# A change to a kernel

A Trainium2 kernel in raw Bass. Each change is traced through the code before it is run; then its result is given, and at the end why.

## The inputs

From the reference program:

~~~python
D_MODEL = 2048
BATCH = 1
SEQ = 256
DEPTH = 2
GRID_W = 64
CTX_LEN = 256
D_MIX = D_MODEL
SGU_WIDTH = D_MIX // 2
SGU_GROUPS = 8
SGU_GROUP_DIM = SGU_WIDTH // SGU_GROUPS
CHUNK = 128
ATTN_WIDTH = D_MIX - SGU_WIDTH
HEAD_DIM = 128
N_Q_HEADS = ATTN_WIDTH // HEAD_DIM
N_KV_HEADS = 2
KV_WIDTH = N_KV_HEADS * HEAD_DIM
Q_BLOCK = 128
ROPE_THETA = 10000.0
EPS = 1e-6
SPLIT_POINTS = (
    SGU_WIDTH,
    2 * SGU_WIDTH,
    3 * SGU_WIDTH,
    3 * SGU_WIDTH + ATTN_WIDTH,
    3 * SGU_WIDTH + ATTN_WIDTH + KV_WIDTH,
    3 * SGU_WIDTH + ATTN_WIDTH + 2 * KV_WIDTH,
)
KV_START = SPLIT_POINTS[3]
KV_END = SPLIT_POINTS[5]
D_IN = SPLIT_POINTS[5] + ATTN_WIDTH
CHUNK_2 = 64
N_EVEN = (DEPTH + 1) // 2
N_ODD = DEPTH // 2
ROPE_THETA_2 = 500000.0
NORM_EPS = 1e-5
A_HEADS = 8
A_HEAD_DIM = 128
A_ROPE_DIM = A_HEAD_DIM // 4
A_NOPE_DIM = A_HEAD_DIM - A_ROPE_DIM
A_V_DIM = 128
A_WIDTH = A_HEADS * A_V_DIM
A_Q_RANK = 512
A_KV_RANK = 256
IDX_HEADS = 16
IDX_DIM = 64
def setup_inputs(seed=0):
    out = dict(first_inputs(seed))
    for name, value in second_inputs(seed + 1).items():
        if name != "x":
            out[name + "_2"] = value
    return out
def setup_inputs(seed=0):
    import zlib
    import numpy as np
    out = dict(_drawn_inputs(seed))
    spreads = {}
    factors = {'ctx': 2.713,
     'norm_w': 3.719,
     'b_mod': 3.207,
     'b_sgu': 5.991,
     'v_norm_w': 7.041,
     'q_norm_w': 8.0,
     'k_norm_w': 8.0,
     'norm_xattn_2': 8.0,
     'norm_mem_2': 8.0,
     'final_norm_2': 23.643,
     'dsa_cq_norm_2': 3.555,
     'dsa_ckv_norm_2': 8.0,
     'dsa_kidx_norm_2': 3.547,
     'rwkv_w2_2': 3.675,
     'rwkv_a0_2': 3.6,
     'rwkv_k_k_2': 117.491,
     'rwkv_k_a_2': 17.704,
     'rwkv_ln_w_2': 25.082,
     'rwkv_ln_b_2': 28.987,
     's5_lam_re_2': 64.0,
     's5_lam_im_2': 22.176,
     's5_log_dt_2': 25.2,
     's5_b_re_2': 30.728,
     's5_b_im_2': 31.28,
     's5_c_re_2': 30.744,
     's5_c_im_2': 31.008,
     's5_b_glu_2': 200.0,
     'norm_ffn_2': 8.0,
     's5_w_glu_2': 38.224,
     'odd_w_in_2': 8.0,
     'odd_w_out_2': 8.0,
     's5_d_2': 8.0}
    for name, (base, spread) in spreads.items():
        noise = np.random.default_rng([zlib.crc32(name.encode()), seed]).standard_normal(out[name].shape)
        drawn = base * np.exp(spread * noise) if base else spread * noise
        out[name] = jnp.asarray(drawn.astype(out[name].dtype))
    for name, factor in factors.items():
        out[name] = (out[name] * factor).astype(out[name].dtype)
    return out
~~~

## The kernel

This version passes the check below. Parts that the changes do not touch are left out, as marked.

~~~python
from contextlib import ExitStack, contextmanager
from collections import defaultdict
import numpy as np
import concourse.bass as bass
from concourse import mybir
from concourse.alu_op_type import AluOpType as ALU
ACT = mybir.ActivationFunctionType
AX = mybir.AxisListType.X
F32 = mybir.dt.float32
F32R = mybir.dt.float32r
I32 = mybir.dt.int32
P = 128
D = 2048
SEQ = 256
TT = SEQ // P
KT = D // P
CH = 512
RING = 8
# ... lines 19 to 23 left out
B_W, B_H, B_D = 1024, 16, 64
RC = 32
NRC = SEQ // RC
FFN = 8192
S5_STEP = 4
NM = SEQ // S5_STEP
# ... lines 30 to 32 left out
DECAY = float(np.exp(np.float32(-0.5)))
# ... lines 34 to 40 left out
        self.e, self.sem, self.own = e, sem, own
# ... lines 42 to 44 left out
        return v if self.i is None or name not in self.slopes else self.i * self.slopes[name] + v
# ... lines 46 to 48 left out
    def up(self, name=None):
        name = name or self.own
        self.cnt[name] += 1
        self.last = (name, self.cnt[name])
        return 1
# ... lines 54 to 57 left out
    def due(self, name, k=1):
        self.seen[name] += k
        return self.at(name, self.seen[name])
    @contextmanager
    def loop(self, n, slopes):
        before = {k: self.cnt[k] + self.seen[k] for k in slopes}
# ... lines 64 to 79 left out
    def __init__(self, name, w, k, cols, tiles, owner, lead=0, split=True, unroll=False):
        self.name, self.w, self.tiles, self.owner, self.split = name, w, tiles, owner, split
# ... lines 82 to 116 left out
    def flat(self):
        return Pair(*(v.rearrange("p k t -> p (k t)") for v in (self.hi, self.lo, self.raw)))
# ... lines 119 to 125 left out
def two_blocks(nc, I, out):
    ctx = ExitStack()
    with ctx:
        sems = {}
        def sem(name):
            if name not in sems:
                sems[name] = ctx.enter_context(nc.semaphore(name))
            return sems[name]
        def sb(name, shape, dt=F32):
            return ctx.enter_context(nc.sbuf_tensor(name, shape, dt))
        BIG_W = 30720
        def over_big(name, off, n):
            with ExitStack() as place:
                if off:
                    place.enter_context(nc.sbuf_tensor(name + "_before", [P, off], F32))
                return place.enter_context(nc.sbuf_tensor(name, [P, n], F32R))
# ... lines 142 to 188 left out
        tp = [ctx.enter_context(nc.psum_tensor(f"tp{i}", [P, CH], F32)) for i in range(4)]
# ... lines 190 to 194 left out
        t_d = dram("t_d", (NRC, B_H, RC, RC))
        kbv_d = dram("kbv_d", (SEQ, 2, 3, CH))
        o_d = dram("o_d", (SEQ, B_W))
# ... lines 198 to 208 left out
        def view(off, *shape):
            return shaped(big[:, off:off + int(np.prod(shape))], *shape)
# ... lines 211 to 256 left out
        gemms = defaultdict(list)
# ... lines 258 to 268 left out
        for n, (key, buf) in enumerate(SUMS):
# ... lines 270 to 272 left out
            halves = (0, 1) if key[0] == 0 or not m.gate else (key[1] % 2 if key[1] > 8 else 0,)
# ... lines 274 to 324 left out
        flat = lambda a: a.rearrange("r h d -> r (h d)")
# ... lines 326 to 422 left out
        w_ar = view(18720, 8, NRC, 2, RC)
        w_bk = view(22816, 8, NRC, 2, RC)
        w_row = view(0, 5, B_W)
        w_t = view(5120, 3, B_W)
        w_t4 = view(26912, B_W)
# ... lines 428 to 442 stand in the diff
        w_T = view(6144, RC, RC)
        w_tm = view(0, RC, RC)
        w_a = view(0, NRC, 8 * RC)
        w_st = [view(o, 8, B_D) for o in (7168, 6656)]
        w_pc = sb("w_pc", [P, 8, NRC])
# ... lines 448 to 451 left out
        w_o = stage
# ... lines 453 to 481 left out
        tb_q = view(29184, S5_STEP, 2, PAIRS)
        tb_d = view(29696, 2, 32)
        tb_m = view(29760, S5_STEP)
# ... lines 485 to 490 stand in the diff
        score_tp, out_tp, act_at = [], [], []
        UP_BLOCKS = CH // P
        s5_banks = []
        o_banks = []
# ... lines 495 to 499 left out
        def _(sp):
# ... lines 501 to 509 left out
            for st in ORDER:
                for g in gemms[st]:
                    for c, s in g.seq:
# ... lines 513 to 517 left out
                        for _ in g.extra.get((c, s), ()):
                            summed += 1
                            free_at.append(("mod_summed", summed))
                    full += g.n * g.tiles
                    per = g.body * g.slots
                    def plain(c0, c1):
# ... lines 524 to 529 stand in the diff
                                load(h, h.cols[hc], hs, q % RING)
                                q += 1
                    first = g.lead + (g.body if g.turns else 0)
                    plain(0, first)
                    if g.turns:
                        with sp.Fori(0, g.turns - 1) as i:
                            for j in range(per):
                                name, v = free_at[q + j - RING]
                                slope = free_at[q + j - RING + per][1] - v if g.turns > 2 else 0
                                sp.wait_ge(sem(name), i * slope + v if slope else v)
# ... lines 540 to 543 left out
            for t in range(TT):
                for h in range(2):
                    cs = slice(h * D // 2, (h + 1) * D // 2)
                    sp.wait_ge(sem("y_ready"), 2 * t + h + 1)
                    sp.dma_start(out[0, t * P:(t + 1) * P, cs], xn2[:, t, cs]).then_inc(sem("y_out"), 16)
            sp.wait_ge(sem("y_out"), 16 * 2 * TT)
        @block.gpsimd
        def _(pool):
            L = Eng(pool, sem, "pool_step")
            def dma(dst, src, name):
                with nc.allow_non_contiguous_dma(reason="small constant"):
                    pool.dma_start(dst, src).then_inc(sem(name), 16)
# ... lines 556 to 662 left out
            for t in range(TT):
# ... lines 664 to 667 left out
                for j, src in ((1, w_t4), (0, hb[:, t, K0:K0 + B_W]), (2, hb[:, t, V0:V0 + B_W])):
                    by_half = src.rearrange("p (h o d) -> p o h d", o=2, d=B_D)
                    for o in range(2):
                        dma(kbv_d[t * P:(t + 1) * P, o, j].rearrange("s (h d) -> s h d", d=B_D), by_half[:, o],
                            "a_out0" if j == 1 and t == 0 else "kbv_out")
            pool.wait_ge(sem("rows_done"), L.due("rows_done"))
            for c in range(NRC):
                pool.wait_ge(sem("a_ready"), L.due("a_ready"))
                for o in range(2):
                    dma(a_d[c].rearrange("(h o) s t -> o s h t", o=2)[o],
                        w_a[64 * o:64 * o + RC, c].rearrange("p (h t) -> p h t", t=RC), f"a_out{c % 2}")
            for j in range(2):
                pool.wait_ge(sem(f"a_out{j}"), 16 * NRC + (0 if j else 32))
# ... lines 681 to 716 stand in the diff
            for l in range(2):
                if l == 0:
                    pool.wait_ge(sem("mem_free"), L.due("mem_free"))
                    for j in range(2):
                        pool.wait_ge(sem(f"kv_out{j}"), 16 * 4)
                else:
# ... lines 723 to 735 left out
                    pool.wait_ge(sem("gemm_full"), groups_done(gemms["odd"][0]))
# ... lines 737 to 746 left out
        def _(pe):
# ... lines 748 to 752 left out
            def begin(owner):
                g = len(owners)
                if g >= 4:
                    pe.wait_ge(sem(owners[g - 4][0]), owners[g - 4][1])
                given[owner] += 1
                owners.append((owner, given[owner]))
                return acc[g % 4]
# ... lines 760 to 783 left out
            def gemm(g, lhs, hook=None, parts=False, late=None, between=None, each=None, apart=None):
# ... lines 785 to 790 left out
                def chunk(c, i, j0, s0, slots=range(g.slots)):
# ... lines 792 to 929 left out
            def reduce_sum(m):
# ... lines 931 to 936 left out
                else:
                    _, bank = tp_bank("tp_free")
# ... lines 939 to 992 left out
            def s5_table_t(q):
# ... lines 994 to 996 left out
                for n in range(8):
                    for z in range(2):
                        for x in range(2):
                            for g in range(2):
                                o = x ^ g
                                rows, r = slice(64 * g, 64 * g + 64), 2 * n + o
# ... lines 1003 to 1087 left out
                        mm.then_inc(sem("unit_full"), E.up("unit_full"))
# ... lines 1089 to 1122 left out
            def even():
# ... lines 1124 to 1147 left out
                            .then_inc(sem("unit_full"), E.up("unit_full"))
# ... lines 1149 to 1153 left out
                    mm.then_inc(sem("unit_full"), E.up("unit_full"))
# ... lines 1155 to 1173 left out
            def rwkv():
                pe.wait_ge(sem("w2_in"), 16 * 4)
                for t in range(TT):
# ... lines 1177 to 1183 left out
                                            start=True, stop=True).then_inc(sem("unit_full"), E.up("unit_full"))
# ... lines 1185 to 1191 left out
                            .then_inc(sem("unit_full"), E.up("unit_full"))
# ... lines 1193 to 1196 left out
                    mm.then_inc(sem("unit_full"), E.up("unit_full"))
# ... lines 1198 to 1202 left out
                pe.wait_ge(sem("tp_free"), tp_given["tp_free"])
                def heads(owner, products, rows_out=RC, at=0):
                    banks = [begin(owner) for _ in range(2)]
                    for hp in range(8):
                        for o in range(2):
                            terms = products(hp, o)
                            n = terms[0][1].free_size()
                            for j, (lt, rhs) in enumerate(terms):
                                mm = pe.matmul(banks[o][64 * o + at:64 * o + at + rows_out, hp * n:(hp + 1) * n], lt, rhs,
                                               start=(j == 0), stop=(j == len(terms) - 1))
                            if hp == 7:
                                mm.then_inc(sem("unit_full"), E.up("unit_full"))
                ks = [slice(0, 64), slice(64, 128)]
                for t in range(TT):
                    turn([hb[:, t, GL0:GL0 + P], hb[:, t, GL0 + P:GL0 + 160]])
                for c in range(NRC):
# ... lines 1219 to 1228 stand in the diff
                    for hp in range(8):
                        for o in range(2):
                            mm = pe.matmul(bank[64 * o:64 * o + 64, hp * B_D:(hp + 1) * B_D], lhs(hp, o), rhs(hp), start=True, stop=True)
                    return mm
                def within(c):
                    by_halves(begin("dve_free"), lambda hp, a: flat(w_b2[:, hp, a]), lambda hp: flat(w_ar[:, hp, c])) \
                        .then_inc(sem("unit_full"), E.up("unit_full"))
                pe.wait_ge(sem("rwkv_in"), 16 * 5)
                for t in range(TT):
                    pe.wait_ge(sem("lora_t"), E.due("lora_t"))
                    at = 2 - 2 * t
                    for half in range(2):
# ... lines 1241 to 1243 left out
                        pe.matmul(bank[:, :], w_lt[0:32, at + 1, :], w_g2[1][0:32, cs], start=False, stop=True) \
                            .then_inc(sem("unit_full"), E.up("unit_full"))
# ... lines 1246 to 1249 left out
                    for t in range(TT):
                        mem_kv(1, c, t)
                def z_begin(c):
# ... lines 1253 to 1260 stand in the diff
                for c in range(NRC):
                    G, v, old = w_G[c % 2], w_v[c % 2], w_st[c % 2]
# ... lines 1263 to 1279 stand in the diff
                        within(c + 1)
                    pe.wait_ge(sem("zu_ready"), E.due("zu_ready"))
# ... lines 1282 to 1289 stand in the diff
            def turned_block(g, bank, c, s, n, parts=False):
                pe.wait_ge(sem("w_lo"), g.w0 + g.seq.index((c, s)) + 1)
                if parts and KS * s % 4 == 0 and n == 0:
                    pe.wait_ge(sem("feat_part"), E.due("feat_part"))
                slot = g.group(c, s)[0] % RING
# ... lines 1295 to 1305 left out
            def xat(l):
# ... lines 1307 to 1309 left out
                heads = range(4)
# ... lines 1311 to 1432 left out
            def odd():
# ... lines 1434 to 1447 left out
                def turn_u(c):
                    pe.wait_ge(sem("u_ready_s5"), E.due("u_ready_s5"))
                    by_g = [tp_bank("act_tp") for _ in range(2)]
                    for n in range(8):
                        for g, (i, bank) in enumerate(by_g):
                            rows = slice(NM * g, NM * g + NM)
# ... lines 1454 to 1458 left out
                def drive(c):
                    pe.wait_ge(sem("ut_ready"), E.due("ut_ready"))
                    for n0 in (0, 4):
                        by_half = [tp_bank("act_tp") for _ in range(2)]
                        for n in range(4):
                            for z in range(2):
                                for x in range(2):
                                    for o in range(2):
                                        g = x ^ o
                                        rows, at = slice(64 * o, 64 * o + 64), (2 * n + z) * NM
# ... lines 1469 to 1479 left out
                def taps(j):
# ... lines 1481 to 1488 left out
                    for x in range(2):
                        for o in range(2):
                            rows, to = slice(64 * o, 64 * o + 64), slice(64 * x, 64 * x + 64)
                            pe.matmul(banks[2 * j + o][to, :], s_h[rows, 0].rearrange("p z r -> p (z r)")[:, 0:NM],
                                      s_ut[rows, 8 * j:8 * j + 4].rearrange("p n g m -> p (n g m)"), start=True, stop=False)
                    for n in range(8):
                        for x in range(2):
                            for o in range(2):
                                g, rows, to = x ^ o, slice(64 * o, 64 * o + 64), slice(64 * x, 64 * x + 64)
# ... lines 1498 to 1509 left out
                def read_out(j):
                    for n in range(8):
                        for z in range(2):
                            for x in range(2):
                                for g in (x, 1 - x):
                                    o = g ^ x
                                    r, rows, to = 2 * n + o, slice(64 * g, 64 * g + 64), slice(64 * x, 64 * x + 64)
                                    mm = pe.matmul(outs[2 * j + o][to, n], s_h[rows, :, z, 16 * j + r], s_C[j][rows, :, z, r, :],
                                                   start=False, stop=(n == 7 and z == 1))
                    mm.then_inc(sem("y_full"), E.up("y_full"))
# ... lines 1520 to 1562 left out
        def _(act):
            E = Eng(act, sem, "act_step")
# ... lines 1565 to 1568 left out
            def take(name):
                nonlocal g_n
                act.wait_ge(sem(name), E.due(name))
                g_n += 1
                return acc[(g_n - 1) % 4][:, :]
            def skip(name, k):
                nonlocal g_n
                E.seen[name] += k
                g_n += k
# ... lines 1578 to 1648 left out
                    .then_inc(sem("act_free"), E.up("act_free"))
# ... lines 1650 to 1657 left out
                    f(junk(t), src(t), ACT.Square, accum_out=stat[:, t:t + 1]).then_inc(sem("act_step"), E.up())
# ... lines 1659 to 1663 left out
                act.wait_ge(sem("act_step"), E.cnt["act_step"])
# ... lines 1665 to 1667 left out
                        .then_inc(sem("act_step"), E.up())
# ... lines 1669 to 1685 left out
                        .then_inc(sem("act_step"), E.up())
# ... lines 1687 to 1706 left out
                                    accum_out=att_s[:, 2 + s:3 + s]).then_inc(sem("act_free"), E.up("act_free"))
# ... lines 1708 to 1724 left out
                act.nop().then_inc(sem("act_free"), E.up("act_free"))
# ... lines 1726 to 1738 left out
            f(silu_c[:, :, 0], cond[:, 0:KT], ACT.Silu).then_inc(sem("act_step"), E.up())
# ... lines 1740 to 1743 left out
            f(s_lam[:, 3], s_lam[:, 3], ACT.Exp).then_inc(sem("act_step"), E.up())
            f(s_lam[:, 5], s_lam[:, 5], ACT.Sin).then_inc(sem("act_step"), E.up())
# ... lines 1746 to 1751 left out
                act.wait_ge(sem("act_step"), E.cnt["act_step"])
                act.wait_ge(sem("act_tp"), E.cnt["act_tp"])
# ... lines 1754 to 1763 left out
                        f(mod_s[:, n % 2], bank, ACT.Copy).then_inc(sem("act_free"), E.up("act_free"))
# ... lines 1765 to 1785 left out
                        f(kvb[:, t], bank, ACT.Copy).then_inc(sem("act_free"), E.up("act_free"))
# ... lines 1787 to 1790 left out
                            .then_inc(sem("act_free"), E.up("act_free"))
# ... lines 1792 to 1798 left out
                    f(junk, src, ACT.Square, accum_out=stat[:, 76 + t:77 + t]).then_inc(sem("act_step"), E.up())
# ... lines 1800 to 1808 left out
                act.wait_ge(sem("act_step"), E.cnt["act_step"])
# ... lines 1810 to 1824 left out
                        f(dst[:, i0:i0 + 8], bank, ACT.Copy, scale=-1.0 if z == 3 else 1.0).then_inc(sem("act_tp"), E.up("act_tp"))
# ... lines 1826 to 1832 left out
                        .then_inc(sem("act_tp"), E.up("act_tp"))
# ... lines 1834 to 1843 left out
                        act.wait_ge(sem("act_step"), E.cnt["act_step"] - 1)
                    f(junk[:, t % 2], x4_b1[:, t], ACT.Square, accum_out=stat[:, t:t + 1]).then_inc(sem("act_step"), E.up())
# ... lines 1846 to 1849 left out
                f(trig[:, 0, :], angle[:, 0, 0:48], ACT.Sin).then_inc(sem("act_step"), E.up())
# ... lines 1851 to 1871 left out
                    act.wait_ge(sem("act_step"), E.cnt["act_step"])
# ... lines 1873 to 1875 left out
                            .then_inc(sem("act_step"), E.up())
# ... lines 1877 to 1882 left out
                        act.wait_ge(sem("act_step"), E.cnt["act_step"])
                        f(stat[:, 20:24], stat[:, 4 * t:4 * t + 4], ACT.Copy, accum_out=stat[:, 16 + t:17 + t]).then_inc(sem("act_step"), E.up())
# ... lines 1885 to 1911 left out
            def block1(l):
# ... lines 1913 to 1928 left out
                def to_mix(c, cs, t, bank):
                    n0 = c * CH
                    if c < 2:
                        f(mix[:, t, n0:n0 + CH], bank, ACT.Gelu_apprx_tanh).then_inc(sem("act_free"), E.up("act_free"))
                    elif c < 4:
                        f(vb[:, t, n0 - 1024:n0 - 1024 + CH], bank, ACT.Gelu_apprx_tanh) \
                            .then_inc(sem("act_free"), E.up("act_free"))
# ... lines 1936 to 1938 left out
                        f(stage[:, za[0] % 2], bank, ACT.Silu).then_inc(sem("act_free"), E.up("act_free"))
# ... lines 1940 to 1942 left out
                    elif l == 0:
# ... lines 1944 to 1950 left out
                        f(q, bank, ACT.Copy).then_inc(sem("act_free"), E.up("act_free"))
# ... lines 1952 to 1955 left out
                        heads = slice(4 * (c - 6), 4 * (c - 5))
                        by_tile = lambda v: v[:, 32:64].rearrange("p (t h) -> p t h", h=8)[:, :, heads]
                        for u in range(4):
                            act.wait_ge(sem("act_step"), E.cnt["act_step"])
# ... lines 1960 to 1962 left out
                                    .then_inc(sem("act_step"), E.up())
                        act.wait_ge(E.last_sem(), E.last_count())
                        f(by_tile(stat2), by_tile(stat), ACT.Sqrt, bias=eps[:, 0:1], scale=1.0 / HD).then_inc(sem("act_step"), E.up())
# ... lines 1966 to 1969 left out
                        f(qb[:, t, n0 - 3072:n0 - 3072 + CH], bank, ACT.Copy).then_inc(sem("act_free"), E.up("act_free"))
# ... lines 1971 to 1985 left out
                skip("unit_full", 2 * g_out.tiles)
# ... lines 1987 to 1992 left out
            def even():
# ... lines 1994 to 1997 left out
                    f(hb[:, t, cs], bank, ACT.Copy, scale=rstd[:, t:t + 1]).then_inc(sem("act_free"), E.up("act_free"))
# ... lines 1999 to 2005 left out
                    .then_inc(sem("act_free"), E.up("act_free")))
# ... lines 2007 to 2009 left out
                    .then_inc(sem("act_free"), E.up("act_free")))
# ... lines 2011 to 2015 left out
                    f(slots[n % 4], bank, ACT.Relu).then_inc(sem("act_free"), E.up("act_free"))
# ... lines 2017 to 2019 left out
                    f(d_kt[:, h, :], take("unit_full")[:, 0:SEQ], ACT.Copy).then_inc(sem("act_free"), E.up("act_free"))
                act.wait_ge(E.last_sem(), E.last_count())
                for h in range(8):
                    f(d_kt[0:32, h, :], d_krt[0:32, :], ACT.Copy).then_inc(sem("act_step"), E.up())
# ... lines 2024 to 2028 left out
                    .then_inc(sem("act_free"), E.up("act_free")))
# ... lines 2030 to 2035 left out
                        .then_inc(sem("act_step"), E.up())
# ... lines 2037 to 2041 left out
                for t in range(TT):
                    skip("unit_full", 4)
                    act.wait_ge(sem("pre_sig"), E.due("pre_sig"))
                    f(w_t[:, 0], w_t[:, 0], ACT.Sigmoid).then_inc(sem("act_step"), E.up())
# ... lines 2046 to 2056 left out
                            .then_inc(sem("act_free"), E.up("act_free"))
                    f(w_pc[:, :, t * 4:t * 4 + 4], banks[2][:, 0:32].rearrange("p (h c) -> p h c", c=4), ACT.Exp,
                            scale=-DECAY).then_inc(sem("act_free"), E.up("act_free"))
                    f(w_t[:, 0], w_t[:, 0], ACT.Exp, scale=-DECAY).then_inc(sem("eexc_ready"), E.up("eexc_ready"))
# ... lines 2061 to 2063 left out
                def spread(dst, src):
                    for o in range(2):
                        f(dst(o), src(o), ACT.Copy).then_inc(sem("act_step"), E.up())
                def spread_done(name):
                    act.wait_ge(sem("act_step"), E.cnt["act_step"])
                    act.nop().then_inc(sem(name), E.count(name))
# ... lines 2070 to 2076 stand in the diff
                skip("unit_full", 2 * NRC)
                act.wait_ge(sem("kbv_out"), E.due("kbv_out", 16 * (6 * TT - 2)))
                for t in range(TT):
                    for half in range(2):
                        f(hb[:, t, K0 + half * CH:K0 + (half + 1) * CH], take("unit_full")[:, :], ACT.Copy) \
                            .then_inc(sem("act_free"), E.up("act_free"))
                act.wait_ge(E.last_sem(), E.last_count())
                act.nop().then_inc(sem("gate_ready"), E.count("gate_ready"))
                skip("unit_full", 1)
                mem_kv(1, 0, 0)
                mem_kv(1, 0, 1)
# ... lines 2088 to 2094 stand in the diff
                for c in range(NRC):
                    round_hi(g_out.q0 + c)
                    if c < NRC - 1:
                        act.wait_ge(sem("z_full"), E.due("z_full"))
                        spread(lambda o: w_a2[ks[o], :, o], lambda o: w_ar[ks[o], :, c + 1, 0])
                        spread_done("bd_ready")
                        skip("unit_full", 1)
                        act.wait_ge(sem("unit_full"), E.seen["unit_full"])
                        spread_t(c + 1)
                        spread(lambda o: w_r2[ks[o], :, o], lambda o: w_ar[ks[o], :, c + 1, 1])
                        spread_done("bd_ready")
                        skip("unit_full", 1)
                        if c < NRC - 2:
                            act.wait_ge(sem("unit_full"), E.seen["unit_full"])
                            spread_b(c + 2)
                            spread_done("bd_ready")
                        skip("unit_full", 1)
# ... lines 2112 to 2120 stand in the diff
                root(B_H)
                root(2 * B_H, B_H)
                for s, k in ((0, 8), (1, 12)):
                    round_hi(g_out.q0 + s + RING)
                    hi_direct(feat_e, TT, (k,))
                stream_to_x(g_out, x4, feat, done=2)
            def xat(l):
                g_q, g_o = gemms[f"xat{l}"]
                def weights(*slots):
                    for s in slots:
                        round_hi(g_q.group(0, s)[0] + RING)
                def k_turned():
                    for t in range(TT):
                        f(xa_kt[:, :, t * P:(t + 1) * P], take_turn()[:, :].rearrange("p (k t) -> p k t", t=P), ACT.Copy) \
                            .then_inc(sem("act_tp"), E.up("act_tp"))
                def q_low(n):
                    f(stage[:, n % 2, 0:SEQ], take("gemm_full")[:, SEQ:], ACT.Copy).then_inc(sem("sq_ready"), E.up("sq_ready"))
# ... lines 2138 to 2207 left out
            def odd():
                g_in, g_glu, g_out = gemms["odd"]
                def u_out(c, cs, t, bank):
                    for la in range(2):
                        rows = slice(64 * la, 64 * la + 64)
# ... lines 2213 to 2218 left out
                        act.wait_ge(sem("act_step"), E.cnt["act_step"])
# ... lines 2220 to 2224 left out
                            .then_inc(sem("act_tp"), E.up("act_tp"))
# ... lines 2226 to 2233 left out
                                .then_inc(sem("act_tp"), E.up("act_tp"))
                    act.wait_ge(E.last_sem(), E.last_count())
                    act.nop().then_inc(sem("bu_ready"), E.count("bu_ready"))
                def s5_each(c, s):
                    if c == 0 and s == 5:
                        bank = take_turn()
                        for la in range(2):
                            for t in range(TT):
                                rows = slice(64 * la + 32 * t, 64 * la + 32 * t + 32)
# ... lines 2243 to 2277 left out
                def y_out(j):
# ... lines 2279 to 2281 left out
                    for o in range(2):
# ... lines 2283 to 2285 left out
                        for g in range(2):
                            rows = slice(64 * (g ^ o), 64 * (g ^ o) + 64)
# ... lines 2288 to 2331 left out
        def _(dve):
            E = Eng(dve, sem, "dve_step")
            g_n, t_n = 0, 0
            def take(name):
                nonlocal g_n
                dve.wait_ge(sem(name), E.due(name))
                g_n += 1
                return acc[(g_n - 1) % 4][:, :]
            def skip(name, k):
                nonlocal g_n
                E.seen[name] += k
                g_n += k
# ... lines 2344 to 2349 left out
            def ts(out, a, s1, s2, op0, op1=None):
                return dve.tensor_scalar(out, a, s1, s2, op0, op1) if op1 is not None else dve.tensor_scalar(out, a, s1, s2, op0)
# ... lines 2352 to 2355 left out
            def blocks(v, d):
                return v.rearrange("p (h d) -> p h d", d=d)
# ... lines 2358 to 3028 left out
            def even():
# ... lines 3030 to 3199 left out
            def rwkv(g_out):
                dve.wait_ge(sem("w2_in"), E.due("w2_in", 16 * 4))
                for t in range(TT):
# ... lines 3203 to 3258 left out
                    for dst, j in ((w_ar, 0), (w_ar, 1), (w_bk, 1), (w_bk, 0)):
                        for h in range(2):
                            bank = turned()[:, :].rearrange("p (h c t) -> p h c t", h=4, t=RC)
                            dve.tensor_copy(dst[:, h * 4:h * 4 + 4, t * 4:t * 4 + 4, j, :], bank) \
                                .then_inc(sem("tp_free"), E.up("tp_free"))
                for t in range(TT):
                    bank, at = turned(), 2 - 2 * t
                    dve.tensor_copy(w_lt[:, at], bank[:, 0:P]).then_inc(sem("dve_step"), E.up())
                    dve.tensor_copy(w_lt[0:32, at + 1], bank[0:32, P:2 * P]).then_inc(sem("tp_free"), E.up("tp_free"))
# ... lines 3268 to 3272 left out
                for c in range(NRC):
                    for o in range(2):
                        rs = slice(64 * o, 64 * o + RC)
                        bank = take("unit_full")
                        tt(blocks(w_a[rs, c], RC), blocks(bank[rs, 0:8 * RC], RC), over(mask32[rs, 0:RC], 8), ALU.mult) \
# ... lines 3278 to 3284 stand in the diff
                dve.wait_ge(E.last_sem(), E.last_count())
                dve.nop().then_inc(sem("a_ready"), E.count("a_ready"))
                for o in range(2):
                    ts(w_mask[:, :, o], mask32[:, :].rearrange("p (j t) -> p j t", j=2), w_odd[:, o:o + 1], None, ALU.mult) \
                        .then_inc(sem("dve_step"), E.up())
                dve.wait_ge(E.last_sem(), E.last_count())
                low, high = slice(0, 2 * RC), slice(2 * RC, 4 * RC)
                def within(c):
                    bank = take("unit_full").rearrange("p (h a t) -> p h a t", a=2, t=RC)
                    for a, rs in ((0, low), (1, slice(0, P))):
                        shape = [rs.stop, 8, 2, RC]
                        tt(w_G[c % 2][rs, a], bank[rs, :, a].unsqueeze(2).to_broadcast(shape),
                           w_mask[rs, a].unsqueeze(1).to_broadcast(shape), ALU.mult) \
                            .then_inc(sem("dve_free" if a else "dve_step"), E.up("dve_free" if a else "dve_step"))
# ... lines 3299 to 3350 left out
                def ln_var(t):
                    o, m = ln_rows(t)
                    dve.tensor_reduce(m, blocks(w_sq, B_D), AX, ALU.add).then_inc(sem("dve_step"), E.up())
                    after()
                    ts(m, m, 1.0 / B_D, 64e-5, ALU.mult, ALU.add).then_inc(sem("ms_ready"), E.up("ms_ready"))
                def ln_scaled(t):
# ... lines 3357 to 3361 left out
                    tt(blocks(o, B_D), blocks(o, B_D), along(sd, B_D), ALU.mult).then_inc(sem("dve_step"), E.up())
# ... lines 3363 to 3370 left out
                    after()
                nonlocal t_n
                aside = [None, lambda: bonus(0), lambda: bonus_bias(0), lambda: bonus(1), lambda: bonus_bias(1),
# ... lines 3374 to 3380 stand in the diff
                    if aside[c]:
                        aside[c]()
                    ts(w_v[c % 2][high].rearrange("p h d -> p (h d)"), take("unit_full")[high, :], -1.0, None, ALU.mult) \
                        .then_inc(sem("dve_free"), E.up("dve_free"))
                    dve.wait_ge(E.last_sem(), E.last_count())
                    dve.nop().then_inc(sem("zu_ready"), E.count("zu_ready"))
                    if c < NRC - 1:
                        within(c + 1)
                        old, new = (w.rearrange("p h d -> p (h d)") for w in (w_st[c % 2], w_st[(c + 1) % 2]))
                        bank = take("unit_full")
                        if c == 0:
                            dve.tensor_copy(new, bank).then_inc(sem("dve_free"), E.up("dve_free"))
                        else:
                            tt(new, old, bank, ALU.add).then_inc(sem("dve_free"), E.up("dve_free"))
                        dve.wait_ge(E.last_sem(), E.last_count())
                        new = w_st[(c + 1) % 2]
                        tt(new, new, along(w_pc[:, :, c], B_D), ALU.mult).then_inc(sem("dve_step"), E.up())
# ... lines 3398 to 3507 left out
            def odd():
# ... lines 3509 to 3564 left out
                def low(c, s):
# ... lines 3566 to 3707 left out
~~~

## The check

Each version is built for the chip and then run in the instruction-level simulator with its race detector on. The run must end, and the outputs must be finite and agree with the reference within bounds. A version can fail by a data race, a semaphore race, a deadlock, NaN or inf, wrong values, a read of memory that it has not written, or a refusal by the build. The simulator fills memory that was never written with NaN and refuses most reads of bytes that still belong to an earlier tile.

## Change 1, to the kernel above

~~~diff
--- before.py
+++ after.py
@@ -428,15 +428,15 @@
         w_lt = view(27936, 4, P)
         w_w2 = view(28960, B_W)
         w_g2 = [v.rearrange("p a b -> p (a b)") for v in (prob[:, :, :], mod_s[:, :, :])]
-        w_tt = view(0, 64, RC)
+        w_tt = view(0, NRC, 4, RC)
         w_v = [view(2048 + 512 * i, 8, B_D) for i in range(2)]
         w_kb2 = [view(3072 + 1024 * i, 8, 2, B_D) for i in range(2)]
         w_G = [view(o, 2, 8, 2, RC) for o in (26912, 5120)]
-        w_z = view(27936, CH)
+        w_z = view(27936, CH // 2)
         w_a2 = view(28448, 8, 2, RC)
         w_r2 = view(28960, 8, 2, RC)
         w_b2 = view(29472, 8, 2, 2, RC)
-        w_t2 = view(7680, 8, 2, RC)
+        w_t2 = view(7680, 4, 2, RC)
         w_mask = hb[:, 0, WL0:WL0 + 4 * RC].rearrange("p (j o t) -> p j o t", j=2, o=2)
         w_odd = att_s[:, 14:16]
         w_A = view(5120, RC, RC)
@@ -485,6 +485,15 @@
         tb_d16 = view(29768, 16)
         tb_dd = view(29792, 8, 16)
         tb_l2 = view(29920, 2, 2, PAIRS)
+        def chunk_in(queue, c):
+            with nc.allow_non_contiguous_dma(reason="rows of two heads"):
+                for o in range(2):
+                    src = kbv_d[c * RC:(c + 1) * RC, o]
+                    for j, row0 in ((0, RC * o), (1, 2 * RC + RC * o)):
+                        queue.dma_start(w_kb2[c % 2][row0:row0 + RC, :, o], src[:, j].rearrange("s (h d) -> s h d", d=B_D)) \
+                            .then_inc(sem(f"kbv_in{c % 2}"), 16)
+                    queue.dma_start(w_v[c % 2][RC * o:RC * o + RC].rearrange("p h d -> p (h d)"), src[:, 2]) \
+                        .then_inc(sem(f"kbv_in{c % 2}"), 16)
         act_turns = []
         mix_turns = []
         up_turns = []
@@ -524,6 +533,10 @@
                         nonlocal q
                         for c, s in g.seq[c0 * g.slots:c1 * g.slots]:
                             for h, hc, hs in (uses[u] for u in g.group(c, s)):
+                                if q == gemms["even"][-1].q0 + RING:
+                                    for chunk in range(NRC - 2):
+                                        sp.wait_ge(sem("y_full"), chunk + 1)
+                                        chunk_in(sp, chunk + 2)
                                 if q >= RING:
                                     name, v = free_at[q - RING]
                                     sp.wait_ge(sem(name), v)
@@ -681,36 +694,31 @@
             dma(w_A.rearrange("p s t -> p (s t)"), a_d.rearrange("c h s t -> (c h) (s t)"), "dve_load")
             pool.wait_ge(sem("kbv_out"), 16 * (6 * TT - 2))
             pool.wait_ge(sem("a_ready"), L.due("a_ready"))
-            by_unit = t_d.rearrange("c h s t -> (c h) s t").rearrange("(u o) s t -> o s u t", o=2)
-            def chunk_in(c):
-                for o in range(2):
-                    src = kbv_d[c * RC:(c + 1) * RC, o]
-                    for j, row0 in ((0, RC * o), (1, 2 * RC + RC * o)):
-                        dma(w_kb2[c % 2][row0:row0 + RC, :, o], src[:, j].rearrange("s (h d) -> s h d", d=B_D), f"kbv_in{c % 2}")
-                    dma(w_v[c % 2][RC * o:RC * o + RC].rearrange("p h d -> p (h d)"), src[:, 2], f"kbv_in{c % 2}")
-            chunk_in(0)
-            chunk_in(1)
+            by_unit = t_d.rearrange("c (g e o) s t -> e o s (c g) t", e=2, o=2)
+            chunk_in(pool, 0)
+            chunk_in(pool, 1)
             pool.wait_ge(sem("solved"), L.due("solved"))
             dma(t_d.rearrange("c h s t -> (c h) (s t)"), w_T.rearrange("p s t -> p (s t)"), "td1_out_t_out")
             pool.wait_ge(sem("td1_out_t_out"), 48)
-            for o in range(2):
-                dma(w_tt[RC * o:RC * o + RC], by_unit[o], "rwkv_in")
+            for e in range(2):
+                for o in range(2):
+                    dma(w_tt[64 * e + RC * o:64 * e + RC * o + RC].rearrange("p c g t -> p (c g) t"), by_unit[e, o], "rwkv_in")
             for j in range(2):
                 pool.wait_ge(sem(f"kv_out{j}"), 16 * 4)
                 dma(w_lnb[j], row(I["rwkv_ln_b_2"][0, j * CH:(j + 1) * CH], CH), "dve_load")
             for c in range(NRC):
                 pool.wait_ge(sem("o_ready"), L.due("o_ready"))
-                for o in range(2):
-                    dma(o_d[c * RC:(c + 1) * RC].rearrange("s (h o d) -> o s h d", o=2, d=B_D)[o],
-                        w_o[RC * o:RC * o + RC, c % 2].rearrange("p (h d) -> p h d", d=B_D), f"o_out{c % 2}")
-                if c + 2 < NRC:
-                    chunk_in(c + 2)
+                for e in range(2):
+                    for o in range(2):
+                        row0 = 64 * e + RC * o
+                        dma(o_d[c * RC:(c + 1) * RC].rearrange("s (g e o d) -> e o s g d", e=2, o=2, d=B_D)[e, o],
+                            w_o[row0:row0 + RC, c % 2, 0:CH // 2].rearrange("p (g d) -> p g d", d=B_D), f"o_out{c % 2}")
                 if c == NRC - 2:
                     dma(w_ln, row(I["rwkv_ln_w_2"][0], B_W), "dve_load")
                 if c == NRC // 2 or c == NRC - 1:
                     t = c // (NRC - 1)
                     for j in range(2):
-                        pool.wait_ge(sem(f"o_out{j}"), 32 * len(range(j, c + 1, 2)))
+                        pool.wait_ge(sem(f"o_out{j}"), 64 * len(range(j, c + 1, 2)))
                     dma(hb[:, t, R0:R0 + B_W], o_d[t * P:(t + 1) * P], f"o_in{t}")
             pool.wait_ge(sem("rwkv_done"), L.due("rwkv_done"))
             dma(x4, x_d.rearrange("(t p) d -> p t d", p=P), "dve_load")
@@ -1219,10 +1227,11 @@
                     heads("dve_free", lambda hp, o: [(w_bk[ks[o], hp, c, 1, :], w_ar[ks[o], hp, c, 0, :])])
                     turn_mem((2 * c,))
                 low, high = slice(0, 2 * RC), slice(2 * RC, 4 * RC)
-                def by_pair(bank, rows, lhs, rhs, start=range(8), stop=range(8)):
+                halves = (low, high)
+                def by_half_rows(bank, lhs, rhs, start=(0, 1), stop=(6, 7)):
                     for hp in range(8):
-                        r = rhs(hp)
-                        mm = pe.matmul(bank[rows, hp * B_D:hp * B_D + r.free_size()], lhs(hp), r, start=hp in start, stop=hp in stop)
+                        e, g = hp % 2, hp // 2
+                        mm = pe.matmul(bank[halves[e], g * B_D:(g + 1) * B_D], lhs(hp), rhs(hp), start=hp in start, stop=hp in stop)
                     return mm
                 flat = lambda v: v.rearrange("p a b -> p (a b)") if len(v.shape) == 3 else v.rearrange("p a b c -> p (a b c)")
                 def by_halves(bank, lhs, rhs):
@@ -1253,8 +1262,8 @@
                     pe.wait_ge(sem(f"kbv_in{c % 2}"), 96 * (c // 2 + 1))
                     pe.wait_ge(sem("G_ready"), E.due("G_ready"))
                     bank = tp_bank("tp_free")[1]
-                    mm = by_pair(bank, low, lambda hp: flat(w_G[c % 2][low, 0, hp]), lambda hp: w_v[c % 2][low, hp],
-                                 start=range(1), stop=() if c else range(7, 8))
+                    mm = by_half_rows(bank, lambda hp: flat(w_G[c % 2][low, 0, hp]), lambda hp: w_v[c % 2][low, hp],
+                                      stop=() if c else (6, 7))
                     return bank, mm
                 z_bank, mm = z_begin(0)
                 mm.then_inc(sem("z_full"), E.up("z_full"))
@@ -1263,17 +1272,20 @@
                     if c:
                         pe.wait_ge(sem("st_ready"), E.due("st_ready"))
                         pe.wait_ge(sem("bd_ready"), E.due("bd_ready"))
-                        by_pair(z_bank, low, lambda hp: flat(w_a2[:, hp]), lambda hp: old[:, hp], start=(), stop=range(7, 8)) \
+                        by_half_rows(z_bank, lambda hp: flat(w_a2[:, hp]), lambda hp: old[:, hp], start=()) \
                             .then_inc(sem("z_full"), E.up("z_full"))
                     pe.wait_ge(sem("bd_ready"), E.due("bd_ready", 1 if c else 2))
                     n, o_bank = tp_bank("act_tp")
                     o_banks.append(n)
                     if c:
-                        by_pair(o_bank, low, lambda hp: flat(w_r2[:, hp]), lambda hp: old[:, hp],
-                                start=range(1), stop=())
+                        by_half_rows(o_bank, lambda hp: flat(w_r2[:, hp]), lambda hp: old[:, hp], stop=())
                     pe.wait_ge(sem("zu_ready"), E.due("zu_ready"))
-                    by_pair(begin("dve_free"), high, lambda hp: flat(w_t2[low, hp]), lambda hp: w_z[low, hp * B_D:(hp + 1) * B_D]) \
-                        .then_inc(sem("unit_full"), E.up("unit_full"))
+                    u_bank = begin("dve_free")
+                    for hp in range(8):
+                        e, g = hp % 2, hp // 2
+                        mm = pe.matmul(u_bank[high, hp * B_D:(hp + 1) * B_D], flat(w_t2[halves[e], g]), w_z[halves[e], g * B_D:(g + 1) * B_D],
+                                       start=True, stop=True)
+                    mm.then_inc(sem("unit_full"), E.up("unit_full"))
                     if c < NRC - 1:
                         if c:
                             pe.wait_ge(sem("bd_ready"), E.due("bd_ready"))
@@ -1282,8 +1294,7 @@
                     if c < NRC - 1:
                         by_halves(begin("dve_free"), lambda hp, o: w_kb2[c % 2][:, hp, o, :], lambda hp: v[:, hp]) \
                             .then_inc(sem("unit_full"), E.up("unit_full"))
-                    by_pair(o_bank, low, lambda hp: flat(G[:, 1, hp]), lambda hp: v[:, hp], start=() if c else range(1),
-                            stop=range(7, 8)) \
+                    by_half_rows(o_bank, lambda hp: flat(G[:, 1, hp]), lambda hp: v[:, hp], start=() if c else (0, 1)) \
                         .then_inc(sem("y_full"), E.up("y_full"))
                     if c < NRC - 1:
                         z_bank, _ = z_begin(c + 1)
@@ -2070,7 +2081,8 @@
                 def spread_b(c):
                     spread(lambda o: w_b2[ks[o], :, :, o], lambda o: w_bk[ks[o], :, c])
                 def spread_t(c):
-                    spread(lambda o: w_t2[RC * o:RC * o + RC, :, o], lambda o: w_tt[RC * o:RC * o + RC, 8 * c:8 * c + 8])
+                    for o in range(2):
+                        f(w_t2[:, :, o], w_tt[:, c], ACT.Copy, scale=w_odd[:, o:o + 1]).then_inc(sem("act_step"), E.up())
                 act.wait_ge(sem("a_ready"), E.due("a_ready", NRC + 1))
                 spread_b(0)
                 spread_done("bd_ready")
@@ -2088,7 +2100,7 @@
                 mem_kv(1, 1, 0)
                 spread_b(1)
                 spread_done("bd_ready")
-                act.wait_ge(sem("rwkv_in"), 16 * 7)
+                act.wait_ge(sem("rwkv_in"), 16 * 9)
                 spread_t(0)
                 spread_done("bd_ready")
                 mem_kv(1, 1, 1)
@@ -2112,9 +2124,9 @@
                     else:
                         skip("unit_full", 1)
                     if c >= 2:
-                        act.wait_ge(sem(f"o_out{c % 2}"), E.due(f"o_out{c % 2}", 32))
+                        act.wait_ge(sem(f"o_out{c % 2}"), E.due(f"o_out{c % 2}", 64))
                     act.wait_ge(sem("y_full"), E.due("y_full"))
-                    f(w_o[0:2 * RC, c % 2], tp[o_banks[c]][0:2 * RC, :], ACT.Copy).then_inc(sem("act_tp"), E.up("act_tp"))
+                    f(w_o[:, c % 2, 0:CH // 2], tp[o_banks[c]][:, 0:CH // 2], ACT.Copy).then_inc(sem("act_tp"), E.up("act_tp"))
                     act.wait_ge(E.last_sem(), E.last_count())
                     act.nop().then_inc(sem("o_ready"), E.count("o_ready"))
                 hi_direct(feat_e, TT, (0, 4))
@@ -3278,7 +3290,7 @@
                             .then_inc(sem("dve_free"), E.up("dve_free"))
                     dve.wait_ge(E.last_sem(), E.last_count())
                     dve.nop().then_inc(sem("a_ready"), E.count("a_ready"))
-                for v in (view(28448, 2048), view(2048, 3072), view(7680, CH)):
+                for v in (view(28448, 2048), view(2048, 3072)):
                     dve.memset(v, 0.0).then_inc(sem("dve_step"), E.up())
                 for o in range(2):
                     tt(w_odd[:, o:o + 1], ind[:, o:o + 1], ind[:, 2 + o:3 + o], ALU.add).then_inc(sem("dve_step"), E.up())
@@ -3374,7 +3386,7 @@
                          None, lambda: ln_mean(0), lambda: ln_center(0)]
                 for c in range(NRC):
                     dve.wait_ge(sem("z_full"), E.due("z_full"))
-                    dve.tensor_copy(w_z[low], tp[t_n % 4][low, :]).then_inc(sem("tp_free"), E.up("tp_free"))
+                    dve.tensor_copy(w_z, tp[t_n % 4][:, 0:CH // 2]).then_inc(sem("tp_free"), E.up("tp_free"))
                     t_n += 2
                     dve.wait_ge(E.last_sem(), E.last_count())
                     dve.nop().then_inc(sem("zu_ready"), E.count("zu_ready"))
~~~

### Trace

1. The hunks, in order.
- Views: `w_tt` becomes [128, 8, 4, 32]; `w_z` 256 columns at 27936; `w_t2` [128, 4, 2, 32] at 7680.
- `chunk_in(queue, c)` becomes shared: six DMAs into `w_kb2[c % 2]` and `w_v[c % 2]` on `kbv_in{c % 2}`.
- SP `plain`: waits on `y_full`, loads chunks 2 to 7.
- Pool: new `by_unit`; four `w_tt` loads on `rwkv_in`; four `o_d` stores per chunk on `o_out`, waits of 64; `chunk_in(c + 2)` removed.
- PE: `by_half_rows` puts `hp` on partitions `halves[hp % 2]`, columns `64 * (hp // 2)`, in `z_bank` and `o_bank`; a new `u_bank` loop signals `unit_full`.
- ACT: `spread_t` scales by `w_odd`; `rwkv_in` wait 16 * 9; `o_out` wait 64; `w_o` copy on 128 partitions.
- DVE: the memset of `view(7680, CH)` is dropped; the `w_z` copy covers 128 partitions by 256.

2. Semaphore counts. `rwkv_in`: PE waits 16 * 5 for earlier loads; five plus four is nine, matching `16 * 9`. The `w_tt` loads follow `solved`, unchanged in place. `o_out`: four DMAs of 16 per chunk give 64. Pool at c = 4 waits 64 * 3 for j = 0 (chunks 0, 2, 4) and 64 * 2 for j = 1; at c = 7, 256 for both. ACT at c = 2 waits 64, at c = 4 128, each before the next store of that parity can issue, since that store needs `o_ready`. `kbv_in`: 96 per chunk, as `96 * (c // 2 + 1)` expects.

3. May SP overwrite `w_v[c % 2]` and `w_kb2[c % 2]` early? Chunk c + 2 loads after `y_full >= c + 1`, raised by the last `o_bank` matmul of chunk c. The PE reads of both buffers in chunk c (`z_begin(c)`, `by_halves`, the `o_bank` group) precede it, and the Trainium skill, page TensorE: Matmul & The Clock Gate, states that matmuls complete in program order. The DVE write to `w_v[c % 2][high]` precedes `zu_ready`, which PE waits on before those matmuls. The source `kbv_d` is covered by the chain `kbv_out` and `a_out0`, pool's `chunk_in(pool, 0)`, `kbv_in0`, PE. Chunk 2's increments on `kbv_in0` come after PE passed its wait of 96. The literal `chunk + 1` assumes no earlier `y_full` increment; the other printed one is in `odd`, and the stage order is left out.

4. Can SP block the weight stream? SP stops before group `q0 + 8` until `y_full` reaches 6. That group refills the slot of `q0`, freed only by `g_out`, which follows `rwkv`. ACT's `round_hi(g_out.q0 + c)` for c = 0 to 7 needs groups `q0` to `q0 + 7`, already issued. PE's `z_begin(c + 2)` waits for a load that needs only `y_full` c + 1, given a trip earlier. No cycle appears. Whether that q falls inside `plain` or in the `Fori` part depends on `g.lead` and `g.turns`, which are left out.

5. Layouts. Head h = 4g + 2e + o in `(g e o)` and hp = h // 2 = 2g + e, so e = hp % 2 and g = hp // 2, as in the PE code. In `c (g e o) s t`, g steps 4096 elements and c steps 16384, so `(c g)` merges. `w_tt` rows 64e + 32o hold head (g, e, o). `w_odd[:, o]` is `ind[:, o] + ind[:, 2 + o]`; `ind` is left out, but `w_odd` already masks `w_mask` by o. `spread_t` writes both o slices on all 128 partitions, so every byte of `w_t2` is written and the dropped memset is not needed. Its input `w_tt[:, c]` is fully written by the four loads, and `w_odd` is written before the last `a_ready`, which ACT awaits with `NRC + 1`. The `o_d` store uses the same `(g e o d)` split, rows 64e + 32o, 256 columns.

6. Written-bits in `z_bank` and `o_bank`. `start=(0, 1)`: hp = 0 clears the bank on partitions 0 to 63, hp = 1 on 64 to 127. The Trainium skill, page PSUM — Partial Sum Buffer, states that a first matmul clears only the quadrants it writes. So hp = 1 leaves hp = 0 alone, hp = 2 to 7 overwrite fresh columns, and the later `start=()` pass accumulates. For c = 0 the final `o_bank` group starts with (0, 1); for c > 0 the `w_r2` group does. The DVE and ACT copies read 128 partitions by 256 columns, all written. Within each group the operands start at the same partition for every hp (`low`, or all 128 rows), so only the column tile changes.

7. The `u_bank` loop. Operands are `flat(w_t2[halves[e], g])` and `w_z[halves[e], ...]`, both [64, 64] and starting at the same partition, which is legal.
- hp = 0: operands at partition 0, output `u_bank[high, 0:64]`.
- hp = 1: operands at partition 64, output `u_bank[high, 64:128]`.
- hp = 4: partition 0, columns 256:320.
- hp = 7: partition 64, columns 448:512.
The row tile comes from where the operands start, so it alternates 0, 64, 0, 64. The output stays on partitions 64 to 127 of one 2 KiB bank. Does anything separate neighbours? The only semaphore is `mm.then_inc(sem("unit_full"), ...)` after the loop, and no wait stands inside it. The Trainium skill, page PSUM — Partial Sum Buffer, says that different row tiles may not access one bank at once, that software must synchronise them, and that two such writes into one bank and quadrant raised the collision error at four or more columns. Here each writes 64 columns into quadrants 2 and 3. Disjoint columns do not help, and program order does not keep row-tiled matmuls from overlapping. The removed call read `low` for all hp, one row tile. Where `heads` alternates rows, it splits banks: it uses `banks[o]` with `ks[o]`. The conflict is present at c = 0 and on every chunk.

8. Remaining places. `w_z` is read after `zu_ready`, raised after the DVE copy completes. The rewrite of `w_t2` in `spread_t(c + 1)` follows `act.wait_ge(sem("unit_full"), E.seen["unit_full"])`, which covers the `u_bank` matmuls. All views shrink, so space cannot grow. The SP loads cast nothing if `kbv_d` has the dtype of the views, which is left out.

9. Weighing. Counts, layouts and accumulation flags agree, and the move of `chunk_in` to SP is ordered by `y_full`, with the placement of its trigger resting on lines left out. The one fault shown by printed lines is in step 7: unsynchronised TensorE writes from two row tiles into the same bank and quadrants, met in the first chunk on every schedule, before any SP chunk load. The forecast is a PSUM bank conflict reported as a data race.

Verdict before the run: it fails with a data race (chance of passing: 17 in 100).

### Result

The version failed with a data race.

~~~text
PsumBankConflict: PSUM bank conflict (core 0): PE WRITE(acc1) and the earlier PE WRITE(acc1) both use PSUM bank 1, partitions 64-95, and nothing orders them: the earlier instruction is PE instruction #7382 and engine PE is only synchronized with PE instructions through #7381. PSUM collision: two Tensor Engine matmuls from different row tiles (stationary operands at SBUF partitions 0 and 64, tiling mode 64x64) write the same PSUM bank quadrant (partitions 64-127 and 64-127) without ordering. The PE array runs different row tiles of one tiling mode concurrently; on trn2 this is NRT error 1004 (PSUM_COLLISION) at 4 or more fp32 columns per matmul and silently wrong sums at 1-2 columns.
Prior Instruction I-11553 :  PE Matmult wait:S[act_free]>=197 out=[dt.float32@acc1_set+32768:[[512, 64], [1, 64]]] in=[dt.float32@big_set+27936:[[30720, 64], [1, 64]], dt.float32@big_set+7680:[[30720, 64], [1, 64]]] start_tensor_calc=True stop_tensor_calc=True tile_size=(64, 64) tile_position=(0, 64) 
Current Instruction I-11554 :  PE Matmult out=[dt.float32@acc1_set+32832:[[512, 64], [1, 64]]] in=[dt.float32@big_set+1994016:[[30720, 64], [1, 64]], dt.float32@big_set+1973760:[[30720, 64], [1, 64]]] start_tensor_calc=True stop_tensor_calc=True tile_size=(64, 64) tile_position=(64, 64) 
~~~

## Trying a fix

Step 7 found it. Instruction I-11553 is `hp = 0`, reading `big` at 7680 from partition 0; I-11554 is `hp = 1`, reading from partition 64. Both write partitions 64-127 of `acc1`. A repair must order the two row tiles; grouping by `e` needs one PE wait, and `z_full` can count it.

~~~diff
--- before.py
+++ after.py
@@ -1282,8 +1282,12 @@
                     pe.wait_ge(sem("zu_ready"), E.due("zu_ready"))
                     u_bank = begin("dve_free")
-                    for hp in range(8):
-                        e, g = hp % 2, hp // 2
-                        mm = pe.matmul(u_bank[high, hp * B_D:(hp + 1) * B_D], flat(w_t2[halves[e], g]), w_z[halves[e], g * B_D:(g + 1) * B_D],
-                                       start=True, stop=True)
+                    for e in range(2):
+                        for g in range(4):
+                            hp = 2 * g + e
+                            mm = pe.matmul(u_bank[high, hp * B_D:(hp + 1) * B_D], flat(w_t2[halves[e], g]), w_z[halves[e], g * B_D:(g + 1) * B_D],
+                                           start=True, stop=True)
+                        if e == 0:
+                            mm.then_inc(sem("z_full"), E.up("z_full"))
+                            pe.wait_ge(sem("z_full"), E.cnt["z_full"])
                     mm.then_inc(sem("unit_full"), E.up("unit_full"))
                     if c < NRC - 1:
@@ -2108,5 +2112,5 @@
                     round_hi(g_out.q0 + c)
                     if c < NRC - 1:
-                        act.wait_ge(sem("z_full"), E.due("z_full"))
+                        act.wait_ge(sem("z_full"), E.due("z_full", 2 if c else 1))
                         spread(lambda o: w_a2[ks[o], :, o], lambda o: w_ar[ks[o], :, c + 1, 0])
                         spread_done("bd_ready")
@@ -3386,5 +3390,5 @@
                          None, lambda: ln_mean(0), lambda: ln_center(0)]
                 for c in range(NRC):
-                    dve.wait_ge(sem("z_full"), E.due("z_full"))
+                    dve.wait_ge(sem("z_full"), E.due("z_full", 2 if c else 1))
                     dve.tensor_copy(w_z, tp[t_n % 4][:, 0:CH // 2]).then_inc(sem("tp_free"), E.up("tp_free"))
                     t_n += 2
~~~

PE finishes the four products of `e = 0` before it starts those of `e = 1`, so the two row tiles never overlap in `u_bank`. The finished z of chunk c is now count 2c + 1 of `z_full` and the half mark 2c + 2; ACT and DVE wait for 2c + 1. A left-out user of `z_full` would break the counts. The SP trigger, whose place in the weight stream rests on left-out lines, may still hide a deadlock. Chance of passing: 69 in 100.

The patched version stopped with an error in the simulator.

~~~text
RuntimeError: Attempt to update semaphore #112 kbv_in0 but it's being used by a software dma
~~~

### A second try, on top of the first

The PSUM fault is gone; one that it hid shows. `kbv_in0` was updated while a software DMA uses it: `chunk_in(pool, 0)` raises it from GpSimd, then `chunk_in(sp, 2)` from Sync, which generates descriptors in hardware. Chunks 1 and 3 do the same to `kbv_in1`. The `queue` argument of the change set this off. This repair separates the two kinds, and without a new semaphore, since the build had none left for one. Pool's `o_out{c % 2}` serves chunks 0 and 1: six DMAs of 16 raise it to 96, and the first `o_d` store of that parity comes only after PE's wait, by way of `y_full` and `o_ready`. The later `o_out` waits then grow by 96, and chunk c from 2 on needs 96 * (c // 2) on `kbv_in{c % 2}`.

~~~diff
--- before.py
+++ after.py
@@ -490,9 +490,10 @@
                 for o in range(2):
                     src = kbv_d[c * RC:(c + 1) * RC, o]
+                    landed = sem(f"kbv_in{c % 2}" if c > 1 else f"o_out{c % 2}")
                     for j, row0 in ((0, RC * o), (1, 2 * RC + RC * o)):
                         queue.dma_start(w_kb2[c % 2][row0:row0 + RC, :, o], src[:, j].rearrange("s (h d) -> s h d", d=B_D)) \
-                            .then_inc(sem(f"kbv_in{c % 2}"), 16)
+                            .then_inc(landed, 16)
                     queue.dma_start(w_v[c % 2][RC * o:RC * o + RC].rearrange("p h d -> p (h d)"), src[:, 2]) \
-                        .then_inc(sem(f"kbv_in{c % 2}"), 16)
+                        .then_inc(landed, 16)
         act_turns = []
         mix_turns = []
@@ -719,5 +720,5 @@
                     t = c // (NRC - 1)
                     for j in range(2):
-                        pool.wait_ge(sem(f"o_out{j}"), 64 * len(range(j, c + 1, 2)))
+                        pool.wait_ge(sem(f"o_out{j}"), 96 + 64 * len(range(j, c + 1, 2)))
                     dma(hb[:, t, R0:R0 + B_W], o_d[t * P:(t + 1) * P], f"o_in{t}")
             pool.wait_ge(sem("rwkv_done"), L.due("rwkv_done"))
@@ -1260,5 +1261,8 @@
                         mem_kv(1, c, t)
                 def z_begin(c):
-                    pe.wait_ge(sem(f"kbv_in{c % 2}"), 96 * (c // 2 + 1))
+                    if c > 1:
+                        pe.wait_ge(sem(f"kbv_in{c % 2}"), 96 * (c // 2))
+                    else:
+                        pe.wait_ge(sem(f"o_out{c % 2}"), 96)
                     pe.wait_ge(sem("G_ready"), E.due("G_ready"))
                     bank = tp_bank("tp_free")[1]
@@ -2129,5 +2133,5 @@
                         skip("unit_full", 1)
                     if c >= 2:
-                        act.wait_ge(sem(f"o_out{c % 2}"), E.due(f"o_out{c % 2}", 64))
+                        act.wait_ge(sem(f"o_out{c % 2}"), E.due(f"o_out{c % 2}", 64 if c > 3 else 96 + 64))
                     act.wait_ge(sem("y_full"), E.due("y_full"))
                     f(w_o[:, c % 2, 0:CH // 2], tp[o_banks[c]][:, 0:CH // 2], ACT.Copy).then_inc(sem("act_tp"), E.up("act_tp"))
~~~

Pool alone raises `o_out0` and `o_out1`, SP alone `kbv_in0` and `kbv_in1`, and no semaphore is added. ACT waits for 160 at c = 2 and 3, then 64 more each time; Pool waits for 288 and 224 at c = 4, and 352 for both at c = 7. SP's loads of one parity reach 96, 192 and 288. A left-out user of `o_out` would break this, and the later chunks have not yet run. Chance of passing: 77 in 100.

The patched version passed the check.

The pass confirms both cures together. The first try's run, stopped at an SP load of chunk 2, had already passed chunk 0's loop over `u_bank`. No run tested the `o_out` counts alone, and nothing ran on a chip. The patch gives up overlap between the two row tiles; SP still loads chunks 2 to 7. That "the build had none left" for a new semaphore is shown by no printed message. The first try's "must order the two row tiles" is too strict: a bank of its own for each row tile would also keep them apart.

## Why change 1 failed

The rule for `u_bank` is in the Trainium skill, page PSUM — Partial Sum Buffer: different row tiles may not use one bank at once, and software must synchronise them. In the passing kernel the removed `by_pair` call read `low` for every hp, a single row tile. A chip would be harmed: the page records error 1004 from four fp32 columns up, and these matmuls write 64.

The rule for `kbv_in0` comes from the simulator: a semaphore that a software DMA uses may not also be updated from SP's queue. Before the change `chunk_in` sent all eight chunks from Pool, so one kind of DMA raised it. The counts were right and did not help. No run shows what a chip would do with the mixed semaphore.

The trace in hindsight. Step 7 decided the first fault and holds. The trace named no second one. Step 9 is false where it calls step 7's fault the one that printed lines show: the two calls `chunk_in(pool, 0)` and `chunk_in(sp, chunk + 2)`, both raising `kbv_in0`, are printed too. Step 2 checked `kbv_in` by its count of 96 per chunk, and steps 3 and 8 looked at order and dtype; none asked which kind of queue raises the semaphore, which now changed between chunks 0 and 1 and the rest. Step 3 rested on left-out lines for the stage order behind `chunk + 1`, step 4 for `g.lead` and `g.turns`, step 5 for `ind`, step 8 for the dtype of `kbv_d`. The patched version keeps the `y_full` waits at `q0 + RING`, the scaled `spread_t` and the SP loads, and it passed, so none of these doubts hid a fault that the check finds.

To carry over. When a change makes matmul operands start in different row tiles, list each matmul's operand start partition against its output bank and quadrants. Matmuls of one tiling mode from different row tiles must not write one bank and quadrant without ordering, even on disjoint columns: use separate banks or quadrants, or put a wait or an explicit drain between them. When a change moves DMAs to another engine's queue, list which queue raises each semaphore as well as its count.
